# A change to a kernel

A Trainium2 kernel in raw Bass. Each change is traced through the code before it is run; then its result is given, and at the end why.

## The inputs

From the reference program:

~~~python
D_MODEL = 1024
BATCH = 1
SEQ = 256
DEPTH = 1
MLA_HEADS = 8
MLA_Q_RANK = 384
MLA_KV_RANK = 256
MLA_NOPE_DIM = 128
MLA_ROPE_DIM = 64
MLA_V_DIM = D_MODEL // MLA_HEADS
ROPE_THETA = 10000.0
Q_BLOCK = 128
DIL_GROUPS = ((128, 1), (512, 4), (2048, 16))
DIL_HEADS = 8
DIL_HEAD_DIM = D_MODEL // DIL_HEADS
N_DIL_HEADS = len(DIL_GROUPS) * DIL_HEADS
REL_BUCKETS = 32
REL_MAX_DIST = 1024
N_EXPERTS = 16
EC_CAPACITY_FACTOR = 2
D_FF_EXPERT = 2 * D_MODEL
N_BRANCHES = 2
NORM_EPS = 1e-6
NEG_INF = -1e30
COLS_DIL = len(DIL_GROUPS) * 3 * DIL_HEADS * DIL_HEAD_DIM
SPLIT_SIZES = (MLA_Q_RANK, MLA_KV_RANK, MLA_ROPE_DIM, COLS_DIL, N_BRANCHES * D_MODEL)
D_IN = sum(SPLIT_SIZES)
DEPTH_2 = 2
N_MIXERS = 2
N_SSD_LAYERS = (DEPTH_2 + N_MIXERS - 1) // N_MIXERS
N_LRU_LAYERS = DEPTH_2 // N_MIXERS
SSD_EXPAND = 2
SSD_D_INNER = SSD_EXPAND * D_MODEL
SSD_HEADDIM = 64
SSD_HEADS = SSD_D_INNER // SSD_HEADDIM
SSD_GROUPS = 4
SSD_HPG = SSD_HEADS // SSD_GROUPS
SSD_D_STATE = 128
def setup_inputs(seed=0):
    out = dict(first_inputs(seed))
    for name, value in second_inputs(seed + 1).items():
        if name != "x":
            out[name + "_2"] = value
    return out
def setup_inputs(seed=0):
    import zlib
    import numpy as np
    out = dict(_drawn_inputs(seed))
    spreads = {}
    factors = {'g_norm_mix': 6.433,
     'g_q_lat': 8.0,
     'g_kv_lat': 8.0,
     'g_norm_ffn': 3.61,
     'ssd_conv_b_2': 3.615,
     'lru_b_in_2': 2.698,
     'lru_conv_b_2': 2.911,
     'lru_b_gx_2': 26.328,
     'lru_b_ga_2': 46.653,
     'lru_b_out_2': 3.82,
     'ffn_conv_b_2': 4.27}
    for name, (base, spread) in spreads.items():
        noise = np.random.default_rng([zlib.crc32(name.encode()), seed]).standard_normal(out[name].shape)
        drawn = base * np.exp(spread * noise) if base else spread * noise
        out[name] = __import__('jax').numpy.asarray(drawn.astype(out[name].dtype))
    for name, factor in factors.items():
        out[name] = (out[name] * factor).astype(out[name].dtype)
    return out
~~~

## The kernel

This version passes the check below. Parts that the changes do not touch are left out, as marked.

~~~python
from contextlib import ExitStack
import concourse.bass as bass
from concourse import mybir
F32 = mybir.dt.float32
BF16 = mybir.dt.bfloat16
I32 = mybir.dt.int32
ALU = mybir.AluOpType
ACT = mybir.ActivationFunctionType
AX = mybir.AxisListType
P = 128
T = 256
TC = T // P
D = 1024
KD = D // P
EPS = 1e-6
NEG = -1e30
Q_RANK, KV_RANK = 384, 256
HEADS, NOPE, ROPE = 8, 128, 64
GROUPS = 3
N_EXP, CAP = 16, 32
COL_KV = Q_RANK
COL_DIL = Q_RANK + KV_RANK + ROPE
COL_GATE = COL_DIL + GROUPS * 3 * D
# ... lines 24 to 29 stand in the diff
PI_3 = TWO_PI - PI_1 - PI_2
ROUND = 12582912.0
# ... lines 32 to 49 left out
def column_map():
    at, pieces, tile = {}, [], 0
    for group in ROW_TILES:
        p = 0
        for name, rows in group:
# ... lines 55 to 64 left out
    return at, pieces, tile
COL, PIECES, N_TILES = column_map()
# ... lines 67 to 79 stand in the diff
LOOPED = ("ffn0", "ffn1")
def early_stream():
    out = ["ada"] * 4 + ["mla_in"] * 2 + ["gates", "uq", "uq", "ukv"] + ["gates"] * 3
# ... lines 83 to 87 left out
def ada_after(j):
    if j < 4:
        return 4 + j
    return 3 + j if 5 <= j <= 8 else None
class Stream:
    def __init__(self):
        self.pos, self.slots, self.need, self.frees, self.incs, self.first = {}, {}, {}, {}, {}, {}
        loads, last = [0] * RING_MOE, [-1] * RING_MOE
        def put(name, phys, p, dmas=1):
            for d in (self.pos, self.slots, self.need, self.frees, self.incs):
                d.setdefault(name, [])
            loads[phys] += dmas
            self.first.setdefault(name, p)
            self.pos[name].append(p)
            self.slots[name].append(phys)
            self.need[name].append(16 * loads[phys])
            self.frees[name].append(last[phys] + 1)
            self.incs[name].append(1)
            last[phys] = p
# ... lines 107 to 144 left out
def proj_done(sems, used, t):
# ... lines 146 to 148 left out
    return sems["pj_ps"], sum(not x[3] for x in A_TILES[:t + 1])
# ... lines 150 to 174 left out
        done += {"mix1": 1, "final": 0}.get(name, chunks)
    return out
# ... lines 177 to 184 stand in the diff
        "h2t_ps", "h2t_ready", "diag_ready", "selb_ps", "sel_ready", "gi_in", "gi_ps", "gi_ready",
        "comb_ready", "xg_ps", "xe_ev", "sg_done", "hd_done", "ht_ps", "ht_ev", "ye_a", "ye_b", "y_ps", "y_acc",
# ... lines 187 to 193 left out
def program(nc, A, out):
    with ExitStack() as ctx:
# ... lines 196 to 198 left out
        slot_in = [ctx.enter_context(nc.semaphore(f"slot_in{i}")) for i in range(RING_MOE)]
        used = ctx.enter_context(nc.semaphore("used"))
        arena = sb("arena", RING_MOE * SLOT + N_MISC)
        const = sb("const", N_CONST)
        cols = sb("cols", N_TILES * P)
        xT_ = sb("xT", KD * T)
        hT_ = sb("hT", KD * T)
        so_ = sb("so", 2 * KD * T)
        stdt = sb("std", T)
        rstd = sb("rstd", T)
        tiny = sb("tiny", 720)
        zb = sb("zb", P, BF16)
        PS = ctx.enter_context(nc.psum_tensor("PS", [P, 8, 512], F32))
        def cst(name):
            a, n = CONST[name]
# ... lines 214 to 220 stand in the diff
        def slot(i, k, n, base=0):
            return arena[:, i * SLOT + base:i * SLOT + base + k * n].rearrange("p (k n) -> p k n", n=n)
        def view(tile, at, k, n):
            return tile[:, at:at + k * n].rearrange("p (k n) -> p k n", n=n)
        mod = tiny[:, 0:48]
        A1, A2, condT = tiny[:, 48:56], tiny[:, 56:64], tiny[:, 64:72]
# ... lines 227 to 233 stand in the diff
        lam_c, lam_a, lam_b, lam_d = (tiny[:, 656 + 16 * i:666 + 16 * i] for i in range(4))
        S4, S6, S8, MISC = 4 * SLOT, 6 * SLOT, 8 * SLOT, RING_MOE * SLOT
        KG = (T, 64, 16)
# ... lines 237 to 243 stand in the diff
        dq = [view(arena, S6 + 1536 * g, 2, T) for g in range(GROUPS)]
        dk = [view(arena, S6 + 1536 * g + 512, 2, T) for g in range(GROUPS)]
        dv = [view(arena, S6 + 1536 * g + 1024, 2, 256) for g in range(GROUPS)]
        prob = [view(arena, S8 + 1024 * i, 2, 512) for i in range(2)]
# ... lines 248 to 251 left out
        dist, delta = view(arena, S8 + 8 * T, 2, T), view(arena, S8 + 10 * T, 2, T)
        qhl = arena[:, S8 + 12 * T:S8 + 12 * T + 4]
        cq_raw, ckv_raw = view(arena, S8, 3, T), view(arena, S8 + 768, 2, T)
        kpe_raw, qpe_raw = arena[:, S8 + 1280:S8 + 1536], view(arena, S8 + 1536, 4, T)
# ... lines 256 to 263 stand in the diff
        cosT, sinT, ropet = (arena[:, MISC + 6368 + T * i:MISC + 6624 + T * i] for i in range(3))
        mtmp = [arena[:, MISC + 7136 + T * i:MISC + 7392 + T * i] for i in range(2)]
        wr = view(arena, MISC + 7648, 8, 32)
# ... lines 267 to 293 left out
        back = "p (r a l) -> p l a r"
        def by_class(ap):
            return ap.rearrange(perm, l=16, a=4, r=4)
        def by_class_out(ap):
            return ap.rearrange("p (r a l) -> p r a l", l=16, a=4, r=4)
# ... lines 299 to 304 left out
        w_ada, w_in = krows(A["w_ada"][0]), krows(A["w_in"][0])
        w_uq, w_ukv, w_out = krows(A["w_uq"][0]), krows(A["w_ukv"][0]), krows(A["w_out"][0])
# ... lines 307 to 316 left out
        def row_piece(name, r0, tile, p, n):
            a = A[name]
            return rows[p:p + n, tile, :], bass.AP(a.tensor, a.offset + r0 * P, [[P, n], [1, P]])
        block = ctx.enter_context(nc.Block())
        @block.sync
        def _(sp):
            def load(name, j, dst, src):
                if ST.frees[name][j]:
                    sp.wait_ge(used, ST.frees[name][j])
                sp.dma_start(dst, src).then_inc(slot_in[ST.slots[name][j]], 16)
            def at(name, j, k, n, base=0):
                return slot(ST.slots[name][j], k, n, base)
            def load_ada(j):
                g, jj = j // 4, j % 4
                load("ada", j, at("ada", j, 2, 2048), w_ada[:, 2 * jj:2 * jj + 2, 2048 * g:2048 * g + 2048])
            def load_gates(j):
                load("gates", j, at("gates", j, 8, 512), w_in[:, :, COL_GATE + 512 * j:COL_GATE + 512 * j + 512])
            def load_dil(j):
                for half in range(2):
                    q, i = (2 * j + half) // 9, (2 * j + half) % 9
                    panel = 3 * (i // 2) + i % 2 if i < 6 else 3 * (i - 6) + 2
                    c = COL_DIL + panel * D + 256 * q
# ... lines 339 to 346 stand in the diff
            small(alog, bass.AP(A["ssd_a_log_2"].tensor, 0, [[0, P], [1, SSD_H]]))
            for hh in range(2):
                with nc.allow_non_contiguous_dma(reason="16 values a partition"):
                    sp.dma_start(dskip[64 * hh:64 * hh + 64, :],
                                  bass.AP(A["ssd_d_2"].tensor, hh, [[0, 64], [2, 16]])
# ... lines 352 to 371 stand in the diff
                    src = (w_gate, w_up)[j // 4][:, bass.ds(e, 1), 2 * (j % 4):2 * (j % 4) + 2, :].rearrange("p o k n -> p (o k) n")
                    dst = slot(si, 2, 2048)
                else:
# ... lines 375 to 387 stand in the diff
                expert_panel(0, q, q)
            with sp.Fori(0, 5) as i:
                for v in range(36):
                    sp.wait_ge(used, 36 * i + p0 + v + 1)
                    expert_panel(3 * i + (9 + v) // 12, (9 + v) % 12, v % RING_MOE)
            for q in range(N_PANELS - 3, N_PANELS):
                sp.wait_ge(used, p0 + q - RING_MOE + 1)
# ... lines 395 to 402 left out
            def ffn_stream(name, layer):
                up, down = krows(A["ffn_w_up_2"][layer]), krows(A["ffn_w_down_2"][layer])
                q0 = ST.first[name]
                def part(i, j):
# ... lines 407 to 410 left out
                    else:
                        sp.dma_start(slot(TAIL_SLOT[j], 4, D), down[:, bass.ds(4 * b - 4, 4), :]).then_inc(slot_in[TAIL_SLOT[j]], 16)
                for j in (0, 1, 3, 4, 5):
                    if ST.frees[name][j]:
                        sp.wait_ge(used, ST.frees[name][j])
                    part(0, j)
                with sp.Fori(1, 4) as i:
                    for j in range(6):
                        sp.wait_ge(used, q0 + 6 * i + j - 5)
                        part(i, j)
                sp.wait_ge(used, q0 + 19)
                sp.dma_start(slot(TAIL_SLOT[0], 4, D), down[:, 28:32, :]).then_inc(slot_in[TAIL_SLOT[0]], 16)
# ... lines 423 to 427 left out
            sp.dma_start(slot(g, NL, P, NL * P), lru_ga).then_inc(slot_in[g], 16)
# ... lines 429 to 432 left out
            for c in range(TC):
                sp.wait_ge(s["out_ev"], 4 * c + 4)
                sp.dma_start(out[0, c * P:(c + 1) * P, :], xout[:, c, :]).then_inc(s["out_stored"], 16)
            sp.wait_ge(s["out_stored"], 16 * TC)
# ... lines 437 to 448 left out
                    pool.memset(pads[:, :, 0:3], 0.0).then_inc(s["pads_zero"], 1)
# ... lines 450 to 463 stand in the diff
                    ins = act.activation(cols[:, P * t:P * t + n], PS[:, b, P * (t % 4):P * (t % 4) + n], ACT.Copy)
                ins.then_inc(s["cols_ready"], 1)
            act.wait_ge(s["rows_t"], 1)
            cols_copy(0, [0])
            act.wait_ge(s["cols_ready"], 1)
            act.activation(condT, cols[:, COL["c"]:COL["c"] + 8], ACT.Silu).then_inc(s["cond_ready"], 1)
            for b in range(4):
                act.wait_ge(s["x_t"], b + 1)
                act.activation(xT_[:, 512 * b:512 * b + 512], PS[:, 2 + b, :], ACT.Copy).then_inc(s["x_ready"], 1)
            def squares(name, src, ready, dst=sq, bias_col=None):
                for p in range((NORM[name][1] + 1) // 2):
# ... lines 475 to 480 left out
                    else:
                        for u in range(n):
                            c = bias_col + 2 * p + u
                            ins = act.activation(dst[:, 2 * p + u, :], src(p, n)[:, u, :], ACT.Square,
                                                 bias=cols[:, c:c + 1])
                    ins.then_inc(s["sq_ready"], 1)
            def root(name):
                i, _, width, _ = NORM[name]
                act.wait_ge(s["ss_ps"], i + 1)
                if i:
                    act.wait_ge(s["rstd_ready"], i)
                act.activation(stdt[:, :], PS[:, norm_bank(name), 0:T], ACT.Sqrt, bias=eps,
                               scale=1.0 / width).then_inc(s["std_ready"], 1)
            def norm_act(name, src, ready, first=(), bias_col=None):
                for sem, v in first:
                    act.wait_ge(s[sem], v)
                act.wait_ge(s["ss_ps"], NORM[name][0])
# ... lines 498 to 505 left out
            act.wait_ge(s["rope_ready"], 2)
            act.activation(sinT, ropet, ACT.Sin).then_inc(s["rope_ready"], 1)
            act.activation(cosT, half_turn, ACT.Sin).then_inc(s["rope_ready"], 1)
            def ada_row(g):
                act.wait_ge(used, ST.pos["ada"][4 * g + 3] + 1)
                act.activation(arow, PS[:, 7 if g else 6, :], ACT.Copy).then_inc(s["ada_row"], 1)
# ... lines 512 to 520 stand in the diff
            act.wait_ge(s["pos_done"], 1)
            act.wait_ge(s["rope_ready"], 4)
            for t in range(3):
                evac(t, cq_raw[:, t, :])
# ... lines 525 to 531 stand in the diff
            root("lat_q")
            evac(7, gaT[:, 1, :])
# ... lines 534 to 543 stand in the diff
            for h in range(HEADS):
                evac(22 + h, kn[:, h, :])
            for i in range(4):
# ... lines 547 to 552 stand in the diff
                if 2 <= a < 8:
                    act.wait_ge(s["pt_ps"], a - 1)
                for c in range(TC):
                    src = PS[:, 2 * (a % 2), T * c:T * c + T] if a < 8 else prob[a % 2][:, c, :]
                    act.activation(prob[a % 2][:, c, 0:w], src, ACT.Exp,
                                   bias=nmx[:, a % 2, c:c + 1], scale=MLA_SCALE if a < 8 else 1.0,
                                   accum_out=den[:, a % 2, c:c + 1]).then_inc(s["p_exp"], 1)
            def pt_copy(a):
# ... lines 561 to 563 left out
                if a < 8:
                    act.activation(probT[a % 2][:, 0:512], PS[:, 2 * (a % 2) + 1, :], ACT.Copy).then_inc(s["pt_ev"], 1)
                else:
                    for b in range(2):
                        act.activation(probT[a % 2][:, 512 * b:512 * b + 512], PS[:, 2 * (a % 2) + b, :],
                                       ACT.Copy).then_inc(s["pt_ev"], 1)
            for a in range(HEADS + 2):
# ... lines 571 to 575 left out
                if a >= 2:
                    act.wait_ge(s["o_ps"], a - 1)
                    act.activation(oaT[:, a - 2, :], PS[:, 2 * (a % 2) + 1, 0:T], ACT.Copy).then_inc(s["o_ev"], 1)
            act.wait_ge(s["pj_ev"], DIL_0)
# ... lines 580 to 609 left out
            for k in range(KD):
                act.wait_ge(s["h2_part"], k // 2 + 1)
                act.activation(hT[:, k, :], hT[:, k, :], ACT.Identity, bias=mod[:, 24 + k:25 + k],
                               scale=A2[:, k:k + 1]).then_inc(s["h_ready"], 1)
# ... lines 614 to 698 left out
            for t in range(NL):
                act.wait_ge(*tile_done(s, used, "ly_ps", ["lru_in"], t))
                c = COL["lru_b_in_2"] + t
                act.activation(yb[:, t, :], PS[:, t % 4, 0:T], ACT.Gelu_apprx_tanh,
                               bias=cols[:, c:c + 1]).then_inc(s["ly_ready"], 1)
            for t in range(NL, 2 * NL):
# ... lines 705 to 708 left out
                act.activation(pads[:, t % 4, 3:3 + T], PS[:, t % 4, 0:T], ACT.Identity,
                               bias=cols[:, c:c + 1]).then_inc(s["ly_ready"], 1)
            for h in range(NL):
                act.wait_ge(*tile_done(s, used, "lg_gate_ps", ["lru_g"], h))
                for half, (dst, b) in enumerate(((gx, "lru_b_gx_2"), (ga, "lru_b_ga_2"))):
                    act.activation(dst[:, h, :], PS[:, h % 4, T * half:T * half + T], ACT.Sigmoid,
                                   bias=cols[:, COL[b] + h:COL[b] + h + 1]).then_inc(s["lsig"], 1)
# ... lines 716 to 735 left out
        def _(pe):
# ... lines 737 to 748 left out
            def square_sum(name, src):
# ... lines 750 to 755 left out
                mm.then_inc(s["ss_ps"], 1)
            def norm_pe(name):
                pe.wait_ge(s["std_ready"], NORM[name][0])
                square_sum(name, sq)
            def rows_turn(b, tiles):
                for t in tiles:
                    n = used_rows(t)
                    mm = pe.transpose(PS[:, b, P * (t % 4):P * (t % 4) + n], rows[0:n, t, :], ident[0:n, 0:n])
                mm.then_inc(s["rows_t"], 1)
            pe.wait_ge(s["const_loaded"], 16)
            pe.wait_ge(s["early_loaded"], 16 * EARLY)
# ... lines 767 to 775 left out
            def ada_rows(j):
                g, jj = j // 4, j % 4
                arrived("ada", j)
                if jj == 0 and g:
                    pe.wait_ge(s["mod_ready"], 2 if g == 1 else 3)
# ... lines 781 to 788 left out
            def ada_turn(g):
                pe.wait_ge(s["ada_row"], g + 1)
                for n in range(4):
                    mm = pe.transpose(PS[:, 7, P * n:P * n + P], arow[:, P * n:P * n + P], ident)
# ... lines 793 to 798 stand in the diff
            def proj(t, dst, pairs, each=None):
# ... lines 800 to 802 left out
                if t >= 3:
                    pe.wait_ge(s["pj_ev"], t - 2)
                dsts = dst if isinstance(dst, list) else [dst]
# ... lines 806 to 812 stand in the diff
                else:
                    mm.then_inc(s["pj_ps"], 1)
            def pbank(t, n=T):
                return PS[:, 4 + t % 3, 0:n]
# ... lines 817 to 828 stand in the diff
                proj(t, pbank(t), [(w[:, k, P * (i % 4):P * (i % 4) + P], hT[:, k, :]) for k in range(KD)])
            gate_tile(6)
            pe.wait_ge(s["pj_ev"], 6)
            pe.wait_ge(s["cols_ready"], 1)
            pe.matmul(PS[:, 0, 0:T], rot, kpe_raw, start=True, stop=True).then_inc(s["rot_ps"], 1)
            square_sum("lat_q", sq)
            gate_tile(7)
            pe.wait_ge(s["mod_ready"], 1)
            for k in range(2):
                pe.wait_ge(s["sq_ready"], PIECE0["lat_kv"] + 1)
                mm = pe.matmul(PS[:, 7, 0:T], ones, sq[:, 4 + k, :], start=(k == 0), stop=(k == 1))
# ... lines 840 to 848 stand in the diff
                w = slot(ST.slots["uq"][j], 3, 768)
# ... lines 850 to 855 left out
            def turn_rope(r):
                pe.wait_ge(s["pj_ev"], 10 + 6 * ((r - 1) // 2) + 4 + (r - 1) % 2 + 1)
                pe.wait_ge(s["rope_tmp"], r - 1)
                pe.matmul(PS[:, r % 2, 0:T], rot, qpe_raw[:, r - 1, :], start=True, stop=True
                          ).then_inc(s["rot_ps"], 1)
            pe.wait_ge(s["h_ready"], 1 + 5)
            w = slot(ST.slots["ukv"][0], 2, 2048)
            for t in range(22, 34):
                if t < 30:
                    proj(t, pbank(t), [(w[:, k, T * (t - 22):T * (t - 22) + P], ckvn[:, k, :]) for k in range(2)])
                else:
                    c, g = (t - 30) // 2, (t - 30) % 2
# ... lines 868 to 879 stand in the diff
                r = slice(64 * (a % 2), 64 * (a % 2) + 64)
                for c in range(TC):
                    q, dst = slice(P * c, P * c + P), PS[:, 2 * (a % 2), T * c:T * c + T]
# ... lines 883 to 900 left out
            pe.wait_ge(s["rope_out"], 5)
            pe.wait_ge(s["rope_tmp"], 5)
            pe.wait_ge(s["pj_ev"], 34)
            pe.wait_ge(s["cols_ready"], 3)
            pe.wait_ge(s["std_ready"], 3)
# ... lines 906 to 1287 left out
        def _(dve):
# ... lines 1289 to 1293 left out
            def ts(o, i, a, b, f, g=None):
                if g is None:
                    return dve.tensor_scalar(o, i, a, None, f)
                return dve.tensor_scalar(o, i, a, b, f, g)
# ... lines 1298 to 1301 left out
            def rms(name):
                i = NORM[name][0]
                dve.wait_ge(s["std_ready"], i + 1)
                dve.reciprocal(rstd[:, :], stdt[:, :]).then_inc(s["rstd_ready"], 1)
                dve.wait_ge(s["rstd_ready"], i + 1)
            pc = "pos_chain"
            dve.wait_ge(s["const_loaded"], 16)
# ... lines 1309 to 1315 left out
            ts(ropet, ang, PI_LIM, -PI_LIM, ALU.min, ALU.max).then_inc(s["rope_ready"], 1)
# ... lines 1317 to 1319 left out
            ts(half_turn, half_turn, PI_LIM, -PI_LIM, ALU.min, ALU.max).then_inc(s["rope_ready"], 1)
# ... lines 1321 to 1337 left out
            tt(sq, xT, rstd[:, :].rearrange("p (o t) -> p o t", o=1).broadcast_to([P, KD, T]),
               ALU.mult).then_inc(s["h_ready"], 1)
# ... lines 1340 to 1346 stand in the diff
                    dve.tensor_copy(bucket[r, c, T:T + 64], bucket[r, c, P * c + 64 * half:P * c + 64 * half + 64])
                link(pc, stt(fold_tmp, dmask[:, c, T + P:512], 0.0, bucket[:, c, P * c:P * c + P], ALU.is_equal,
                             ALU.mult))
# ... lines 1350 to 1372 stand in the diff
                        else:
                            ins = ts(o, hot, value, None, ALU.mult)
                    at += KG[g]
# ... lines 1376 to 1385 stand in the diff
                for h in range(h0, h0 + 4):
                    ins = tt(bias[h][:, :, T + 64:T + P], bias[h][:, :, T:T + 64], dmask[:, :, T + 64:T + P], ALU.add)
                link("bias_fold", ins)
# ... lines 1389 to 1395 stand in the diff
                b0 = COL["b_ada"] + 16 * g
                tt(mod[:, 16 * g:16 * g + 16].rearrange("p (q n) -> p q n", n=4), src,
                   cols[:, b0:b0 + 16].rearrange("p (q n) -> p q n", n=4), ALU.add).then_inc(s["mod_ready"], 1)
            def gain(dst, g, at, done):
                dve.wait_ge(s["mod_ready"], done)
                stt(dst, mod[:, at:at + 8], 1.0, cols[:, COL[g]:COL[g] + 8], ALU.add, ALU.mult
                    ).then_inc(s["mod_ready"], 1)
# ... lines 1403 to 1408 stand in the diff
                for sem, v in wait:
                    dve.wait_ge(s[sem], v)
                rms(name)
                for k in range(chunks):
                    stt(dst(k), src(k), gain(k), rstd[:, :], ALU.mult, ALU.mult).then_inc(s["h_ready"], 1)
            for n in range(6):
                bias_add(n)
            def rope(r, raw, dst):
                dve.wait_ge(s["rot_ps"], r + 1)
                if r == 0:
                    dve.wait_ge(s["rope_ready"], 4)
                tt(ropet, PS[:, r % 2, 0:T], sinT, ALU.mult).then_inc(s["rope_tmp"], 1)
                link("mix_tmp", tt(dst, raw, cosT, ALU.mult))
                dve.wait_ge(s["rope_tmp"], r + 1)
                tt(dst, dst, ropet, ALU.add).then_inc(s["rope_out"], 1)
                dve.wait_ge(s["rope_out"], r + 1)
# ... lines 1425 to 1435 left out
            def max_part(a):
                p = prob[a % 2]
                dve.wait_ge(s["s_ps"], a + 1)
                if a < 8:
                    dve.tensor_reduce(mx[:, a % 2, :], PS[:, 2 * (a % 2), :].rearrange("p (c t) -> p c t", t=T), AX.X,
                                      ALU.max).then_inc(s["s_read"], 1)
                    dve.wait_ge(s["s_read"], a + 1)
                    ts(nmx[:, a % 2, :], mx[:, a % 2, :], -MLA_SCALE, None, ALU.mult).then_inc(s["nmx_ready"], 1)
# ... lines 1444 to 1447 left out
                ins.then_inc(s["s_read"], 1)
                dve.wait_ge(s["s_read"], a + 1)
                link("max_chain", dve.tensor_reduce(mx[:, a % 2, :], p, AX.X, ALU.max))
                ts(nmx[:, a % 2, :], mx[:, a % 2, :], -1.0, None, ALU.mult).then_inc(s["nmx_ready"], 1)
# ... lines 1452 to 1459 left out
            for a in range(HEADS + 1):
                if a:
                    norm_part(a - 1)
                if a < HEADS:
# ... lines 1464 to 1470 stand in the diff
            dve.wait_ge(s["g_ready"], 2)
            tt(oaT, oaT, gaT, ALU.mult).then_inc(s["oa_gated"], 1)
            dve.wait_ge(s["oa_gated"], 1)
            def mix(a):
# ... lines 1475 to 1478 left out
                tt(tmp, PS[:, 2 * (a % 2), 0:T], gbT[:, h, :], ALU.mult).then_inc(s["o_read"], 1)
# ... lines 1480 to 1486 stand in the diff
                max_part(a0 + 1)
                norm_part(a0)
                norm_part(a0 + 1)
                if q < 2:
                    for n in range(step, step + 6):
                        bias_add(n)
                    modulation(q + 1)
# ... lines 1494 to 1500 stand in the diff
                    gain(A2, "g_norm_ffn", 32, 4)
                    bias_fold(4)
            for k in range(KD):
                dve.wait_ge(s["x1_ps"], k // 2 + 1)
                stt(xT[:, k, :], PS[:, 4 + k // 2, T * (k % 2):T * (k % 2) + T], mod[:, 16 + k:17 + k], xT[:, k, :],
                    ALU.mult, ALU.add).then_inc(s["x_new"], 1)
            dve.wait_ge(s["h_ready"], NORM["ffn1"][3])
            rms("ffn1")
            both = rstd[:, :].rearrange("p (o t) -> p o t", o=1).broadcast_to([P, 2, T])
            for p in range(4):
                dve.wait_ge(s["x_new"], 2 * p + 2)
                tt(hT[:, 2 * p:2 * p + 2, :], xT[:, 2 * p:2 * p + 2, :], both, ALU.mult).then_inc(s["h2_part"], 1)
# ... lines 1513 to 1515 left out
            ts(rmx, rrec, -1.0, None, ALU.mult).then_inc(s["nrmx_ready"], 1)
# ... lines 1517 to 1724 left out
            for h0 in range(0, NL, LRU_GROUP):
                for h in range(h0, h0 + LRU_GROUP):
# ... lines 1727 to 1729 left out
                    stt(lt[:, h, :], ga[:, h, :], 1.0, lt[:, h, :], ALU.add, ALU.mult).then_inc(s["lb_chain"], 1)
                for h in range(h0, h0 + LRU_GROUP):
                    dve.wait_ge(s["lb_sqrt"], h + 1)
                    link("mix_tmp", tt(gx[:, h, :], gx[:, h, :], lt[:, h, :], ALU.mult))
                    dve.tensor_tensor_scan(ga[:, h, :], la[:, h, :], gx[:, h, :], 0.0, ALU.mult,
                                           ALU.add).then_inc(s["lh_ready"], 1)
# ... lines 1736 to 1743 left out
def shape_constants():
    import numpy as np
    c = np.zeros((P, N_CONST), np.float32)
    r = np.arange(P)
    def put(name, v):
        a, n = CONST[name]
        c[:, a:a + n] = v
    put("ident", np.eye(P))
    put("tri", r[:, None] <= r[None, :])
    put("ones", 1.0)
    put("after", r[:, None] > r[None, :])
    m = np.zeros((P, P), np.float32)
    for j in range(P):
        if j % 64 < 32:
            m[j + 32, j] = -1.0
        else:
            m[j - 32, j] = 1.0
    put("rot", m)
    put("iota", np.arange(T)[None, :])
    f = np.float32(10000.0) ** (-np.arange(0, 64, 2, dtype=np.float32) / np.float32(64))
# ... lines 1764 to 1769 stand in the diff
    mask = np.full((P, 2, 512), NEG, np.float32)
    for ch in range(2):
        q = 128 * ch + r
        near = np.abs(token[None, :] - token[q][:, None]) <= 64
        mask[:, ch, 0:T][near] = 0.0
        own = q
        mask[:, ch, T:T + P][(own[:, None] // 64) == (own[None, :] // 64)] = 0.0
        mask[:, ch, T + P:512][(own[:, None] // 16) == (own[None, :] // 16)] = 0.0
    return c, mask.reshape(P, 1024)
_INS = ["x", "c", "positions", "w_ada", "b_ada", "g_norm_mix", "w_in", "g_q_lat", "g_kv_lat", "w_uq", "w_ukv",
        "rel_bias", "w_out", "g_norm_ffn", "w_router", "w_gate", "w_up", "w_down", "g_final", "norm_mix_pre_2",
        "norm_mix_post_2", "norm_ffn_pre_2", "norm_ffn_post_2", "ssd_w_in_2", "ssd_conv_w_2", "ssd_conv_b_2",
        "ssd_dt_bias_2", "ssd_a_log_2", "ssd_d_2", "ssd_norm_2", "ssd_w_out_2", "lru_w_in_2", "lru_b_in_2",
        "lru_conv_w_2", "lru_conv_b_2", "lru_w_gx_2", "lru_b_gx_2", "lru_w_ga_2", "lru_b_ga_2", "lru_lambda_2",
        "lru_w_out_2", "lru_b_out_2", "ffn_w_up_2", "ffn_conv_w_2", "ffn_conv_b_2", "ffn_w_down_2"]
def kernel(**inputs):
# ... lines 1786 to 1791 left out
    def give(name, a):
        a = _np.ascontiguousarray(a)
        arrays[f"in_{name}_dram"] = a
        args[name] = nc.dram_tensor(f"in_{name}_dram", a.shape, _mybir.dt.from_np(a.dtype), kind="ExternalInput").ap()
    for name in _INS:
        give(name, inputs[name])
    for name, a in zip(("shape_const", "dil_mask"), shape_constants()):
        give(name, a)
    out = nc.dram_tensor("out_0_dram", (1, T, D), F32, kind="ExternalOutput").ap()
    program(nc, args, out)
    r = _run(nc, [arrays], core_ids=[0])
    return r.results[0]["out_0_dram"]
~~~

## The check

Each version is built for the chip and then run in the instruction-level simulator with its race detector on. The run must end, and the outputs must be finite and agree with the reference within bounds. A version can fail by a data race, a semaphore race, a deadlock, NaN or inf, wrong values, a read of memory that it has not written, or a refusal by the build. The simulator fills memory that was never written with NaN and refuses most reads of bytes that still belong to an earlier tile.

## Change 1, to the kernel above

~~~diff
--- before.py
+++ after.py
@@ -24,6 +24,8 @@
 MLA_SCALE = (NOPE + ROPE) ** -0.5
 DIL_SCALE = 128.0 ** -0.5
 BUCKETS = 32
+BUCKET_IDS = [b for b in range(BUCKETS) if b != BUCKETS // 2]
+N_BUCKETS = len(BUCKET_IDS)
 BUCKET_STARTS = (15, 27, 50, 91, 166, 305, 559)
 TWO_PI = 6.283185307179586
 PI_1, PI_2 = 6.28125, 0.0019350051879882812
@@ -67,13 +69,13 @@
 EARLY = len(ROW_TILES[0])
 CONST = {"ident": (0, 128), "tri": (128, 128), "ones": (256, 128), "after": (384, 128),
          "rot": (512, 128), "iota": (640, 256), "freq": (896, 1), "eps": (897, 1), "token": (898, 1),
-         "same_expert": (899, 16)}
-N_CONST = 915
+         "same_expert": (899, 16), "bucket_row": (915, 1)}
+N_CONST = 916
 RING_A, RING_MOE, RING_TAIL = 4, 9, 6
 SLOT = 4096
 MOE_SLOT = (4, 5, 1, 2, 6, 7, 8, 3, 0)
 TAIL_SLOT = (2, 3, 0, 4, 5, 1)
-N_MISC = 8690
+N_MISC = 8688
 N_PANELS = 12 * N_EXP
 TAIL = [("ssd_z", 4), ("ssd_dt", 1), ("ssd_x", 6), ("ssd_out", 4), ("ffn0", 25), ("lru_in", 5),
         ("lru_g", 1), ("lru_out", 3), ("ffn1", 25)]
@@ -177,8 +179,8 @@
 NORM = norm_list()
 SEMS = ["x_loaded", "pos_loaded", "bias_in", "const_loaded", "early_loaded", "small_loaded", "router_in",
         "rows_t", "cols_ready", "x_t", "x_ready", "cond_ready", "ada_row", "ada_col", "mod_ready",
-        "pos_chain", "rope_ready", "pos_done", "bias_hot", "bias_dve", "bias_fold", "sq_ready", "ss_ps",
-        "std_ready", "rstd_ready", "h_ready", "h1_ready", "pj_ps", "pj_ev", "rot_ps", "rope_tmp", "rope_out",
+        "pos_chain", "rope_ready", "pos_done", "bias_hot", "bias_dve", "bias_fold", "near_ready", "far_t", "far_bt", "far_ps", "far_hot", "far_out", "far_ready", "sq_ready", "ss_ps",
+        "std_ready", "rstd_ready", "h_ready", "h1_act", "h1_dve", "pj_ps", "pj_ev", "rot_ps", "rope_tmp", "rope_out",
         "s_ps", "s_read", "max_chain", "nmx_ready", "p_exp", "rden_ready", "p_norm", "pt_ps", "pt_ev",
         "o_ps", "o_ev", "o_read", "g_ready", "oa_gated", "mix_tmp", "mix_ready", "x1_ps", "x_new", "h2_part",
         "wr_zero", "lgt_ps", "lgt_ev", "lg_ps", "rt_chain", "nrmx_ready", "lg_exp", "aff_ready", "aft_ps",
@@ -214,7 +216,8 @@
             return const[:, a:a + n]
         ident, ones, tri, after, rot = (cst(n) for n in ("ident", "ones", "tri", "after", "rot"))
         tri_ones = const[:, 128:384]
-        iota, freq, eps, token, same_expert = (cst(n) for n in ("iota", "freq", "eps", "token", "same_expert"))
+        iota, freq, eps, token, same_expert, bucket_row = (
+            cst(n) for n in ("iota", "freq", "eps", "token", "same_expert", "bucket_row"))
         sq_, oa_ = so_[:, 0:KD * T], so_[:, KD * T:2 * KD * T]
         xT, hT, sq, oaT = (t.rearrange("p (k t) -> p k t", t=T) for t in (xT_[:, :], hT_[:, :], sq_, oa_))
         mixT = sq
@@ -227,7 +230,7 @@
         mx, nmx, den, rden = (view(tiny, 80 + 8 * i, 2, 2) for i in range(4))
         rmx, rsum, rrec = tiny[:, 112:114], tiny[:, 114:116], tiny[:, 116:118]
         lg, aff = (view(tiny, 128 + 32 * i, 2, 16) for i in range(2))
-        entry = [tiny[:, 192 + 32 * u:192 + 32 * u + GROUPS * HEADS] for u in range(2)]
+        table4 = tiny[:, 192:200]
         dskip = tiny[:, 256:272]
         dtb, alog = tiny[:, 272:304], tiny[:, 304:336]
         dt_, da, dts, dtz, dtw = (view(tiny, 336 + 64 * i, 2, 32) for i in range(5))
@@ -237,7 +240,7 @@
         KC = sum(KG)
         bias = [view(arena, S4 + 1024 * h, 2, 512) for h in range(HEADS)]
         xtok = view(arena, S6, 2, D)
-        rows = view(arena, S6 + 4096, N_TILES, P)
+        rows = view(arena, MISC, N_TILES, P)
         qn, kn = view(arena, S6, 8, T), view(arena, S6 + 2048, 8, T)
         qpe, kpe = view(arena, S6 + 4096, 4, T), arena[:, S6 + 5120:S6 + 5376]
         gaT = view(arena, S6 + 5376, 8, T)
@@ -256,8 +259,13 @@
         cqn, ckvn = view(arena, S8 + 2560, 3, T), view(arena, S8 + 3328, 2, T)
         vm = view(sq_, 0, 2, D)
         gbT = view(arena, MISC, 8, T)
-        bucket, *onehot = (view(arena, MISC + 2048 + 2 * KC * i, 2, KC) for i in range(3))
-        fold_tmp = arena[:, MISC + 2048 + 4 * KC:MISC + 2048 + 4 * KC + P]
+        bucket = view(arena, MISC + 2048, 2, KC)
+        onehot = [view(arena, MISC + 2720 + 640 * i, 2, T + 64) for i in range(2)]
+        fold_tmp = arena[:, MISC + 3360:MISC + 3360 + P]
+        far_hot = view(arena, MISC + 1024, 4, T)
+        far_bucket = arena[0:16, MISC + 7904:MISC + 8160]
+        far_bias = arena[:, MISC + 8160:MISC + 8416]
+        far = far_bias.rearrange("p (c j h) -> p c h j", c=TC, h=HEADS)
         table = arena[:, MISC + 4064:MISC + 4832]
         dmask = view(arena, MISC + 4832, 2, 512)
         arow = arena[:, MISC + 5856:MISC + 6368]
@@ -339,8 +347,15 @@
                     load("dil", j, at("dil", j, 8, 256, 2048 * half), w_in[:, :, c:c + 256])
             def small(dst, src):
                 sp.dma_start(dst, src).then_inc(s["small_loaded"], 16)
+            sp.dma_start(const[:, :], A["shape_const"]).then_inc(s["const_loaded"], 16)
+            for piece in PIECES[:EARLY]:
+                sp.dma_start(*row_piece(*piece)).then_inc(s["early_loaded"], 16)
             for j in range(4):
                 load_ada(j)
+            load("mla_in", 0, at("mla_in", 0, 8, Q_RANK), w_in[:, :, 0:Q_RANK])
+            load("mla_in", 1, at("mla_in", 1, 8, 320), w_in[:, :, COL_KV:COL_DIL])
+            load_gates(0)
+            load("uq", 0, at("uq", 0, 3, 768), w_uq[:, :, 0:768])
             for piece in PIECES[EARLY:]:
                 small(*row_piece(*piece))
             small(dtb, bass.AP(A["ssd_dt_bias_2"].tensor, 0, [[0, P], [1, SSD_H]]))
@@ -352,20 +367,10 @@
                                   ).then_inc(s["small_loaded"], 16)
             with nc.allow_non_contiguous_dma(reason="16 values a row"):
                 sp.dma_start(wr[:, :, 0:N_EXP], w_router).then_inc(s["router_in"], 16)
-            load("mla_in", 0, at("mla_in", 0, 8, Q_RANK), w_in[:, :, 0:Q_RANK])
-            load("mla_in", 1, at("mla_in", 1, 8, 320), w_in[:, :, COL_KV:COL_DIL])
-            load_gates(0)
-            for j in range(2):
-                load("uq", j, at("uq", j, 3, 768), w_uq[:, :, 768 * j:768 * j + 768])
+            load("uq", 1, at("uq", 1, 3, 768), w_uq[:, :, 768:1536])
             load("ukv", 0, at("ukv", 0, 2, 2048), w_ukv[:, :, :])
             for j in range(1, 4):
                 load_gates(j)
-            for j in range(18):
-                load_dil(j)
-                if ada_after(j) is not None:
-                    load_ada(ada_after(j))
-            for j in range(2):
-                load("out", j, at("out", j, 4, D), w_out[:, 4 * j:4 * j + 4, :])
             def expert_panel(e, j, r):
                 si = MOE_SLOT[r]
                 if j < 8:
@@ -375,13 +380,22 @@
                     src = w_down[:, bass.ds(4 * e + j - 8, 1), :, :].rearrange("p o k n -> p (o k) n")
                     dst = slot(si, 4, D)
                 sp.dma_start(dst, src).then_inc(slot_in[si], 16)
+            for j in range(18):
+                load_dil(j)
+                if ada_after(j) is not None:
+                    load_ada(ada_after(j))
+                if j == 13:
+                    sp.wait_ge(s["s_read"], 12)
+                    expert_panel(0, 0, 0)
+            for j in range(2):
+                load("out", j, at("out", j, 4, D), w_out[:, 4 * j:4 * j + 4, :])
             p0 = ST.first["moe"]
-            for q in range(RING_MOE):
+            for q in range(1, RING_MOE):
                 phys = MOE_SLOT[q]
                 if phys < RING_A:
                     sp.wait_ge(used, ST.moe_frees[q])
-                elif phys < 6:
-                    sp.wait_ge(s["s_read"], 12 + 4 * (phys - 4))
+                elif phys == 5:
+                    sp.wait_ge(s["s_read"], 16)
                 else:
                     sp.wait_ge(s["o_ps"], 16)
                     sp.wait_ge(s["oa_gated"], 1)
@@ -450,14 +464,14 @@
         @block.scalar
         def _(act):
             act.dma_start(posi, bass.AP(A["positions"].tensor, 0, [[0, P], [1, T]])).then_inc(s["pos_loaded"], 16)
-            for piece in PIECES[:EARLY]:
-                act.dma_start(*row_piece(*piece)).then_inc(s["early_loaded"], 16)
-            act.dma_start(const[:, :], A["shape_const"]).then_inc(s["const_loaded"], 16)
             for c in range(TC):
                 act.dma_start(xtok[:, c, :], A["x"][0, c * P:(c + 1) * P, :]).then_inc(s["x_loaded"], 16)
             act.dma_start(dmask.rearrange("p a b -> p (a b)"), A["dil_mask"]).then_inc(s["bias_in"], 16)
             act.dma_start(table, bass.AP(A["rel_bias"].tensor, 0, [[0, P], [1, BUCKETS * GROUPS * HEADS]])
                           ).then_inc(s["bias_in"], 16)
+            for j in range(4):
+                act.dma_start(table4[32 * j:32 * j + 32, :],
+                              A["rel_bias"][:, 2 * HEADS:3 * HEADS]).then_inc(s["bias_in"], 16)
             def cols_copy(b, tiles):
                 for t in tiles:
                     n = used_rows(t)
@@ -512,9 +526,9 @@
             ada_row(0)
             act.wait_ge(s["mod_ready"], 2)
             act.wait_ge(s["h_ready"], 1)
-            for k in range(KD):
+            for k in range(0, KD, 2):
                 act.activation(by_class_out(hT[:, k, :]), by_class(sq[:, k, :]), ACT.Identity,
-                               bias=mod[:, k:k + 1], scale=A1[:, k:k + 1]).then_inc(s["h1_ready"], 1)
+                               bias=mod[:, k:k + 1], scale=A1[:, k:k + 1]).then_inc(s["h1_act"], 1)
             def evac(t, dst, n=T):
                 act.wait_ge(*proj_done(s, used, t))
                 act.activation(dst, PS[:, 4 + t % 3, 0:n], ACT.Copy).then_inc(s["pj_ev"], 1)
@@ -525,7 +539,8 @@
             for t in range(3, 5):
                 evac(t, ckv_raw[:, t - 3, :])
             evac(5, kpe_raw)
-            act.wait_ge(s["h1_ready"], 8)
+            act.wait_ge(s["h1_act"], 4)
+            act.wait_ge(s["h1_dve"], 4)
             squares("lat_q", lambda p, n: cq_raw[:, 2 * p:2 * p + n, :], lambda p: ("pj_ev", min(3, 2 * p + 2)))
             squares("lat_kv", lambda p, n: ckv_raw, lambda p: ("pj_ev", 5), sq[:, 4:6, :])
             evac(6, gaT[:, 0, :])
@@ -534,10 +549,8 @@
             root("lat_kv")
             evac(8, gaT[:, 2, :])
             evac(9, gaT[:, 3, :])
-            act.wait_ge(s["rows_t"], 2)
-            cols_copy(1, range(1, 4))
-            act.wait_ge(s["rows_t"], 3)
-            cols_copy(2, range(4, N_TILES))
+            act.wait_ge(s["far_out"], 1)
+            act.activation(far_bias, PS[:, 2, 0:T], ACT.Copy).then_inc(s["far_ready"], 1)
             for t in range(12):
                 j, u = t // 6, t % 6
                 evac(10 + t, qn[:, 4 * j + u, :] if u < 4 else qpe_raw[:, 2 * j + u - 4, :])
@@ -547,6 +560,10 @@
                 evac(30 + i, vm[:, i // 2, 512 * (i % 2):512 * (i % 2) + 512], 512)
             for i in range(4):
                 evac(34 + i, gaT[:, 4 + i, :])
+            act.wait_ge(s["rows_t"], 2)
+            cols_copy(2, range(1, 4))
+            act.wait_ge(s["rows_t"], 3)
+            cols_copy(3, range(4, N_TILES))
             def exps(a):
                 w = T if a < 8 else 512
                 act.wait_ge(s["nmx_ready"], a + 1)
@@ -793,6 +810,11 @@
                 mm.then_inc(s["ada_col"], 1)
             pe.wait_ge(s["cond_ready"], 1)
             for j in range(4):
+                if j == 3:
+                    pe.wait_ge(s["near_ready"], 1)
+                    for c in range(TC):
+                        mm = pe.transpose(PS[0:16, 2, P * c:P * c + P], bucket[:, c, T + 64:KC], ident)
+                    mm.then_inc(s["far_t"], 1)
                 ada_rows(j)
             pe.wait_ge(s["std_ready"], 1)
             ada_turn(0)
@@ -806,7 +828,7 @@
                 n = len(pairs) // len(dsts)
                 for i, (l, r) in enumerate(pairs):
                     if each:
-                        pe.wait_ge(s[each], i + 1)
+                        pe.wait_ge(s[each[i % 2]], i // 2 + 1)
                     mm = pe.matmul(dsts[i // n], l, r, start=(i % n == 0), stop=(i % n == n - 1))
                 if is_last:
                     mm.then_inc(used, ST.incs[name][j])
@@ -817,12 +839,30 @@
             w = slot(ST.slots["mla_in"][0], 8, Q_RANK)
             for t in range(3):
                 proj(t, pbank(t), [(w[:, k, P * t:P * t + P], hT[:, k, :]) for k in range(KD)],
-                     None if t else "h1_ready")
+                     None if t else ("h1_act", "h1_dve"))
+                if t == 0:
+                    pe.wait_ge(s["far_bt"], 1)
+                    pe.wait_ge(s["cols_ready"], 1)
+                    for m in range(4):
+                        mm = pe.matmul(PS[:, m // 2, T * (m % 2):T * (m % 2) + T],
+                                       ident[0:16, 4 * m:4 * m + 4].rearrange("p (j o) -> p j o", o=1
+                                                                              ).broadcast_to([16, 4, 32]),
+                                       far_bucket, start=True, stop=True)
+                        if m % 2:
+                            mm.then_inc(s["far_ps"], 1)
             w = slot(ST.slots["mla_in"][1], 8, 320)
             for t in range(3, 5):
                 proj(t, pbank(t), [(w[:, k, P * (t - 3):P * (t - 3) + P], hT[:, k, :]) for k in range(KD)])
             proj(5, [PS[64 * r:64 * r + 64, 6, 0:T] for r in range(2)],
                  [(w[:, k, 256:320], hT[:, k, :]) for r in range(2) for k in range(KD)])
+            pe.wait_ge(s["far_hot"], 2)
+            for c in range(TC):
+                for j in range(16):
+                    r = slice(32 * (j % 4), 32 * (j % 4) + 32)
+                    at = P * c + HEADS * j
+                    mm = pe.matmul(PS[:, 2, at:at + HEADS], far_hot[r, j // 4, P * c:P * c + P], table4[r, :],
+                                   start=True, stop=True)
+            mm.then_inc(s["far_out"], 1)
             def gate_tile(t):
                 i = t - 6 if t < 10 else t - 30
                 w = slot(ST.slots["gates"][i // 4], 8, 512)
@@ -840,9 +880,6 @@
             mm.then_inc(s["ss_ps"], 1)
             gate_tile(8)
             gate_tile(9)
-            pe.wait_ge(s["small_loaded"], 16 * (len(PIECES) - EARLY + 4))
-            rows_turn(1, range(1, 4))
-            rows_turn(2, range(4, N_TILES))
             pe.wait_ge(s["h_ready"], 1 + 3)
             for t in range(10, 22):
                 j, u = (t - 10) // 6, (t - 10) % 6
@@ -868,12 +905,16 @@
                     proj(t, pbank(t, 512),
                          [(ckvn[:, k, P * c:P * c + P],
                            w[:, k, :].rearrange("p (h c) -> p h c", c=T)[:, 4 * g:4 * g + 4, P:T]) for k in range(2)])
-                if t == 23:
-                    pe.wait_ge(s["cols_ready"], 2)
                 if t in (24, 26, 28, 30):
                     turn_rope((t - 24) // 2 + 1)
             for t in range(34, 38):
                 gate_tile(t)
+                if t == 34:
+                    pe.wait_ge(s["small_loaded"], 16 * (len(PIECES) - EARLY + 4))
+                    pe.wait_ge(s["far_ready"], 1)
+                    rows_turn(2, range(1, 4))
+                    pe.wait_ge(s["std_ready"], 2)
+                    rows_turn(3, range(4, N_TILES))
             def mla_scores(a):
                 if a >= 2:
                     pe.wait_ge(s["p_exp"], 2 * a - 2)
@@ -1340,7 +1381,7 @@
             for start in BUCKET_STARTS:
                 link(pc, stt(near, dist, float(start), near, ALU.is_ge, ALU.add))
             dve.memset(tiny[:, 118:119], 0.0).then_inc(s["pos_done"], 1)
-            dve.wait_ge(s["bias_in"], 32)
+            dve.wait_ge(s["bias_in"], 96)
             for c in range(TC):
                 for half in range(2):
                     r = slice(64 * half, 64 * half + 64)
@@ -1350,23 +1391,24 @@
                 link(pc, dve.tensor_reduce(bucket[:, c, T + 64:KC], fold_tmp.rearrange("p (b j) -> p j b", j=16),
                                            AX.X, ALU.add))
             def bias_hot(n):
-                b = n % BUCKETS
-                dve.tensor_copy(entry[n % 2], table[:, b * (GROUPS * HEADS):(b + 1) * (GROUPS * HEADS)])
-                ts(onehot[n % 2], bucket, iota[:, b:b + 1], None, ALU.is_equal).then_inc(s["bias_hot"], 1)
+                b = BUCKET_IDS[n % N_BUCKETS]
+                ts(onehot[n % 2], bucket[:, :, 0:T + 64], iota[:, b:b + 1], None, ALU.is_equal
+                   ).then_inc(s["bias_hot"], 1)
             def bias_add(n, part=None):
-                h0, u = 4 * (n // BUCKETS), n % 2
+                h0, u, b = 4 * (n // N_BUCKETS), n % 2, BUCKET_IDS[n % N_BUCKETS]
                 if part != 1:
                     dve.wait_ge(s["bias_dve"], n)
-                    if n < 2 * BUCKETS - 1:
+                    if n < 2 * N_BUCKETS - 1:
                         bias_hot(n + 1)
                     dve.wait_ge(s["bias_hot"], n + 1)
                 heads = range(h0, h0 + 4) if part is None else range(h0 + 2 * part, h0 + 2 * part + 2)
                 at = 0
-                for g in range(GROUPS):
+                for g in range(2):
                     for h in heads:
                         o, hot = bias[h][:, :, at:at + KG[g]], onehot[u][:, :, at:at + KG[g]]
-                        value = entry[u][:, g * HEADS + h:g * HEADS + h + 1]
-                        if n % BUCKETS:
+                        c = b * GROUPS * HEADS + g * HEADS + h
+                        value = table[:, c:c + 1]
+                        if n % N_BUCKETS:
                             ins = stt(o, hot, value, o, ALU.mult, ALU.add)
                         elif g == 0:
                             ins = stt(o, hot, value, dmask[:, :, 0:T], ALU.mult, ALU.add)
@@ -1376,10 +1418,11 @@
                 if part != 0:
                     ins.then_inc(s["bias_dve"], 1)
             def bias_fold(h0):
-                dve.wait_ge(s["bias_dve"], BUCKETS * (h0 // 4 + 1))
+                dve.wait_ge(s["bias_dve"], N_BUCKETS * (h0 // 4 + 1))
+                dve.wait_ge(s["far_ready"], 1)
                 for h in range(h0, h0 + 4):
                     for c in range(TC):
-                        third = bias[h][:, c, T + 64:KC].rearrange("p (o j) -> p o j", o=1).broadcast_to([P, 8, 16])
+                        third = far[:, c, h, :].rearrange("p (o j) -> p o j", o=1).broadcast_to([P, 8, 16])
                         ins = tt(bias[h][:, c, T + P:512].rearrange("p (b j) -> p b j", j=16),
                                  dmask[:, c, T + P:512].rearrange("p (b j) -> p b j", j=16), third, ALU.add)
                 link("bias_fold", ins)
@@ -1389,7 +1432,10 @@
                 for h in range(h0, h0 + 4):
                     ins = tt(bias[h][:, :, T:T + 64], bias[h][:, :, T:T + 64], dmask[:, :, T:T + 64], ALU.add)
                 link("bias_fold", ins)
+            dve.memset(tiny[:, 119:120], 0.0).then_inc(s["near_ready"], 1)
             bias_hot(0)
+            dve.wait_ge(s["far_t"], 1)
+            dve.tensor_copy(far_bucket, PS[0:16, 2, 0:T]).then_inc(s["far_bt"], 1)
             def modulation(g):
                 dve.wait_ge(s["ada_col"], g + 1)
                 src = PS[:, 7, :].rearrange("p (n q r) -> p q n r", n=4, r=32)[:, :, :, 0]
@@ -1403,6 +1449,14 @@
             dve.wait_ge(s["cols_ready"], 1)
             modulation(0)
             gain(A1, "g_norm_mix", 8, 1)
+            dve.wait_ge(s["mod_ready"], 2)
+            for k in range(1, KD, 2):
+                ts(by_class_out(hT[:, k, :]), by_class(sq[:, k, :]), A1[:, k:k + 1], mod[:, k:k + 1], ALU.mult,
+                   ALU.add).then_inc(s["h1_dve"], 1)
+            for i in range(2):
+                dve.wait_ge(s["far_ps"], i + 1)
+                ts(far_hot[:, 2 * i:2 * i + 2, :], PS[:, i, :].rearrange("p (m t) -> p m t", t=T), bucket_row, None,
+                   ALU.is_equal).then_inc(s["far_hot"], 1)
             def norm_dve(name, src, dst, gain, wait=()):
                 i, chunks, width, base = NORM[name]
                 dve.wait_ge(s["h_ready"], base)
@@ -1464,7 +1518,7 @@
                     bias_add(16 + a, 0)
                     max_part(a)
                     bias_add(16 + a, 1)
-            for n in range(24, BUCKETS):
+            for n in range(24, N_BUCKETS):
                 bias_add(n)
             bias_fold(0)
             dve.wait_ge(s["o_ev"], 8)
@@ -1480,7 +1534,7 @@
                 dve.wait_ge(s["o_read"], h + 1)
                 tt(by_time_out(mixT[:, h, :]), by_time(oaT[:, h, :]), by_time(tmp), ALU.add
                    ).then_inc(s["mix_ready"], 1)
-            step = BUCKETS
+            step = N_BUCKETS
             for q in range(4):
                 a0 = 8 + 2 * q
                 max_part(a0)
@@ -1494,7 +1548,7 @@
                 mix(a0)
                 mix(a0 + 1)
                 if q < 2:
-                    for n in range(step + 6, step + 16):
+                    for n in range(step + 6, step + 16 - q):
                         bias_add(n)
                     step += 16
                 if q == 1:
@@ -1764,6 +1818,7 @@
     put("freq", f.astype(np.float32)[r % 32][:, None])
     put("eps", EPS)
     put("token", r[:, None])
+    put("bucket_row", r[:, None] % 32)
     put("same_expert", r[:, None] % 32 == np.arange(16)[None, :])
     i = np.arange(T)
     token = 16 * (i % 16) + 4 * ((i % 64) // 16) + i // 64
~~~

### Trace

1. Hunks in order.
- Constants: `BUCKET_IDS` drops bucket 16 and `N_BUCKETS` is 31. `const` gains `bucket_row` at 915. `N_MISC` goes from 8690 to 8688.
- Semaphores: seven `near_`/`far_` names are new, and `h1_ready` splits into `h1_act` and `h1_dve`.
- Views: `table4` is tiny 192:200, `rows` moves to MISC, and `onehot` shrinks. `far_hot`, `far_bucket` and `far_bias` are new.
- Sync queue: const and early rows come first, small loads move later, and expert panel 0 is issued after dil 13.
- Scalar queue: four `table4` DMAs are added, `hT` is written for even k only, `far_bias` is evacuated, and the cols copies move to banks 2 and 3.
- PE: far transposes, replication and table matmuls use banks 0, 1 and 2. `rows_turn` moves to t == 34.
- Vector: `bias_in` is 96, groups are 2, the fold reads `far`, and odd k of `hT` is written here.

2. Space. The arena loses 2 floats and `const` gains 1, so the total falls by 4 bytes per partition. `tiny` is unchanged. The total does not grow. `far_bias` ends at 8416, below 8688. Users of the MISC tail stand in omitted lines.

3. Does `rows` at MISC meet `far_hot` at MISC+1024? `rows_turn(…, range(4, N_TILES))` writes one bank at `P * (t % 4)`, so N_TILES is at most 8 and `rows` ends at or before MISC+1024. `far_hot` covers 1024..2048 and `bucket` 2048..2720. `onehot` covers 2720..3360 and 3360..4000, and `table` starts at 4064. `fold_tmp` 3360..3488 shares `onehot[1]`, but its last reader is linked before `bias_hot(1)` on the same engine. `wr` ends at 7904, where `far_bucket` begins. The named views are clean.

4. Bucket count. Bucket 16 would need a positive direction with distance 0, which the integer positions exclude. Trips: 24..30 finish the first half at 31. At q=0, 31..36 and 37..46 run. At q=1, step is 47, so 47..52 and then `range(53, 62)` run. The total is 62 = 2*31, which `bias_fold(4)` waits for. `bias_hot(n+1)` stops at n=61. The shortened range and the fold count agree.

5. Far path values. `bucket[:, c, 320:336]` is transposed to [16,128] per chunk in bank 2, and the vector copy fills `far_bucket` [16,256]. The replication weights are `ident[0:16, 4m:4m+4]` broadcast to [16,4,32], so output partition 32u+o carries bucket row 4m+u. For m=0..3 the destinations are bank 0 halves, then bank 1 halves, with `far_ps` 1 and 2. `is_equal` with p % 32 gives the one-hot. For j=5, r is 32:64 and the middle index is 1, hence row 4+1. For j=15, the output column is 120..127, inside 128. `far` reads (c j h) as p c h j, which matches `P * c + HEADS * j + h`. `table4` holds columns 16..23 of all 32 buckets in each quadrant, and `bias_in` counts 2+4 DMAs = 96.

6. Are the far banks free? Bank 0 held tile 0 of rows, and `cols_ready` 1 is awaited. Bank 2 held x: the PE waits `near_ready`, and the vector queue signals it only after the normalised x (`h_ready`), which follows `std_ready`, after the scalar copies of x. Before the table matmuls reuse bank 2, `far_hot` 2 implies `far_bt`. The rope matmul on bank 0 also follows the `far_hot` 2 wait. `rows_turn(2)` waits `far_ready`, and `rows_turn(3)` waits `std_ready` 2, the latent-q root. Scores of head 1 write bank 2, and the printed `pe.wait_ge(s["cols_ready"], 3)` stands ahead of the attention stage. This closes the loss of the old t == 23 wait.

7. Do the 32 table matmuls collide among themselves? They have K=32 at partitions 0, 32, 64, 96 in turn, all into bank 2. The Trainium skill's PSUM page says different row tiles of one mode writing one bank × quadrant at the same time raise a collision on silicon, with 8 columns wide enough. No semaphore stands between j=0 and j=1. They are one engine's queue, and the TensorE page says matmuls start and complete in program order, but it also has row tiles overlap in time. Their columns are disjoint and each is its own `start=True`, `stop=True` group, so bit clearing cannot alter data. An address-based race detector sees no shared bytes. This is a real hazard on the chip, and stays open as the main risk in the check.

8. Deadlock walk. The PE at ada 3 waits `near_ready`. The vector queue needs only const, positions, `bias_in` and the first norm, whose sums must be issued before the ada loop because the PE waits `std_ready` directly after it. The vector queue then waits `far_t`, issued before ada 3. `far_bt` precedes `modulation(0)`. `proj(0)` needs 4 of each h1 count: i=0 → act 1, i=1 → dve 1, i=7 → dve 4. `far_ps` follows `proj(0)`, and `far_hot`, `far_out`, `far_ready` follow in that order. Scalar waits `far_out` after evac 9, and the PE issued it before gate tile 6. No cycle appears.

9. Split `hT`. Scalar takes even k and vector odd k, so their rows are disjoint. Vector reads `A1` after `mod_ready` 2. `sq` is overwritten by latent squares only after `h1_act` 4 and `h1_dve` 4. Both pointer scalars are fp32.

10. Early expert panel. The sync queue waits `s_read` 12 after dil 13. Scores a=8..11 need q=0 and q=1, halves up to 14, which is dil j=7, and ada loads up to 11 are already issued. Slot 4 holds bias heads 0..3, whose last reads are a=8..11, so 12 is exact. Panel 1 in slot 5 waits 16. The remaining loop starts at 1, so no panel is loaded twice.

11. Moved cols copies. Tile 0 has its own early count, and `modulation(0)` and `gain(A1)` wait only 1. Latent gains are consumed before the later copies; their map lines are left out. `rows` is read at t == 34 after the full `small_loaded` count, and scalar writes nothing printed to `gbT` before `rows_t` 3.

12. Weighing: counts, banks and buffers close. The riskiest new access is the row-tiled series into bank 2. It is ordered by the PE queue and disjoint in columns, and `far_hot` 2 before it and `far_out` after it guard it against other engines. The forecast is a pass, with a bank conflict as the chief alternative.

Verdict before the run: it passes the check (chance of passing: 66 in 100).

### Result

The version was refused by the build.

~~~text
AssertionError: matmul: the stationary operand (lhsT) lowers to [[916, 16], [1, 4], [0, 32]], which must be a [K, M] pattern with exactly one free dimension (got 3 dims including the partition dim); slice or rearrange lhsT so its free dims merge (the compiler back end: "RHS AP can only have one free dimension")
  line 1856, in kernel: program(nc, args, out)
  line 752, in program: @block.tensor
  line 847, in _: mm = pe.matmul(PS[:, m // 2, T * (m % 2):T * (m % 2) + T],
~~~

## Trying a fix

The message names the replication matmul that writes `PS[:, m // 2, ...]`. Its stationary operand is `ident[0:16, 4 * m:4 * m + 4]`, rearranged and broadcast to `[16, 4, 32]`. In `[[916, 16], [1, 4], [0, 32]]`, 916 is the row of `const` over 16 partitions, 4 columns step by 1, and 32 repeats step by 0. Those last two dims cannot merge, while one free dimension is required. Change 1 added this operand. A repair has to supply 128 stored weights a partition for each `m`, ready before the matmul. The upper half of `far_hot`, MISC+1536 to MISC+2048, has exactly 512 floats and is written only after `far_ps` 2, hence after all four reads, so it costs no memory. The table matmuls' `far_hot` slices and `table4[r, :]` already have one free dimension.

~~~diff
--- before.py
+++ after.py
@@ -265,4 +265,5 @@
         far_hot = view(arena, MISC + 1024, 4, T)
         far_bucket = arena[0:16, MISC + 7904:MISC + 8160]
+        far_rep = arena[0:16, MISC + 1536:MISC + 2048]
         far_bias = arena[:, MISC + 8160:MISC + 8416]
         far = far_bias.rearrange("p (c j h) -> p c h j", c=TC, h=HEADS)
@@ -842,10 +843,9 @@
                      None if t else ("h1_act", "h1_dve"))
                 if t == 0:
-                    pe.wait_ge(s["far_bt"], 1)
+                    pe.wait_ge(s["far_bt"], 2)
                     pe.wait_ge(s["cols_ready"], 1)
                     for m in range(4):
                         mm = pe.matmul(PS[:, m // 2, T * (m % 2):T * (m % 2) + T],
-                                       ident[0:16, 4 * m:4 * m + 4].rearrange("p (j o) -> p j o", o=1
-                                                                              ).broadcast_to([16, 4, 32]),
+                                       far_rep[:, P * m:P * m + P],
                                        far_bucket, start=True, stop=True)
                         if m % 2:
@@ -1435,4 +1435,7 @@
             dve.memset(tiny[:, 119:120], 0.0).then_inc(s["near_ready"], 1)
             bias_hot(0)
+            dve.tensor_copy(far_rep.rearrange("p (j o) -> p j o", o=32),
+                            ident[0:16, 0:16].rearrange("p (j o) -> p j o", o=1).broadcast_to([16, 16, 32])
+                            ).then_inc(s["far_bt"], 1)
             dve.wait_ge(s["far_t"], 1)
             dve.tensor_copy(far_bucket, PS[0:16, 2, 0:T]).then_inc(s["far_bt"], 1)
~~~

Column 32k+o of `far_rep` holds `ident` column k, so slice m gives output partition 32u+o bucket row 4m+u in one free dimension. Both vector copies count on `far_bt`, and the PE waits for 2. `far_ps` 2 guards the reuse, and `rows` ends by MISC+1024. No space is added. Left-out views in MISC could still overlap the early write, and the build refusal may have hidden a fault in the row-tiled table matmuls or the moved loads. Chance of passing: 70 in 100.

The patched version failed with a data race.

~~~text
PsumBankConflict: PSUM bank conflict (core 0): PE WRITE(PS) and the earlier PE WRITE(PS) both use PSUM bank 2, partitions 0-31, and nothing orders them: the earlier instruction is PE instruction #124 and engine PE is only synchronized with PE instructions through #91. PSUM collision: two Tensor Engine matmuls from different row tiles (stationary operands at SBUF partitions 0 and 32, tiling mode 32x128) write the same PSUM bank quadrant (partitions 0-127 and 0-127) without ordering. The PE array runs different row tiles of one tiling mode concurrently; on trn2 this is NRT error 1004 (PSUM_COLLISION) at 4 or more fp32 columns per matmul and silently wrong sums at 1-2 columns. Order the two with a semaphore wait, or put them on different banks. (neuron-cc's scheduler fences such pairs, in a pass concourse does not run; Tile serializes the accesses to each PSUM bank.)
[cut]
~~~

### A second try, on top of the first

The first fault is gone: the kernel now builds and runs, and the hazard that step 7 left open shows. The message reports bank 2 and stationary operands at partitions 0 and 32, in mode 32x128. Those belong to `far_hot[r, ...]` with j=0 and j=1, where `r` moves by 32 each turn. PE is synchronized only through #91, short of #124, so the queue alone orders the pair. Change 1 added this series. Every turn changes the row tile, while all 32 outputs share bank 2. A repair has to put a completion wait at each change of row tile. Grouping the matmuls by `j % 4` leaves three changes and keeps bank 2 and its single copy. The four replication matmuls all start at partition 0, so they need no wait. The message is cut.

~~~diff
--- before.py
+++ after.py
@@ -551,5 +551,5 @@
             evac(8, gaT[:, 2, :])
             evac(9, gaT[:, 3, :])
-            act.wait_ge(s["far_out"], 1)
+            act.wait_ge(s["far_out"], 4)
             act.activation(far_bias, PS[:, 2, 0:T], ACT.Copy).then_inc(s["far_ready"], 1)
             for t in range(12):
@@ -857,11 +857,14 @@
                  [(w[:, k, 256:320], hT[:, k, :]) for r in range(2) for k in range(KD)])
             pe.wait_ge(s["far_hot"], 2)
-            for c in range(TC):
-                for j in range(16):
-                    r = slice(32 * (j % 4), 32 * (j % 4) + 32)
-                    at = P * c + HEADS * j
-                    mm = pe.matmul(PS[:, 2, at:at + HEADS], far_hot[r, j // 4, P * c:P * c + P], table4[r, :],
-                                   start=True, stop=True)
-            mm.then_inc(s["far_out"], 1)
+            for u in range(4):
+                if u:
+                    pe.wait_ge(s["far_out"], u)
+                r = slice(32 * u, 32 * u + 32)
+                for c in range(TC):
+                    for j in range(u, 16, 4):
+                        at = P * c + HEADS * j
+                        mm = pe.matmul(PS[:, 2, at:at + HEADS], far_hot[r, j // 4, P * c:P * c + P],
+                                       table4[r, :], start=True, stop=True)
+                mm.then_inc(s["far_out"], 1)
             def gate_tile(t):
                 i = t - 6 if t < 10 else t - 30
~~~

Each group of eight matmuls stays in one row tile, and its last one raises `far_out` before the next group starts. The scalar queue waits for all 4, so its copy of bank 2 follows every group. The 32 outputs and their operands are the same as before. The waits depend only on earlier PE work, so they add no cycle. What remains is a later fault that this one stopped the run from reaching, such as a left-out use of the moved buffers. Chance of passing: 77 in 100.

The patched version passed the check.

The run confirms both repairs together: the build accepts `far_rep`, and the check finds no conflict in bank 2 or in the reused half of `far_hot`. It does not test either hunk alone, and the patched version was not run on a chip. The patch cures both faults. It orders the row tiles at three places and keeps the whole change. Both tries call their repair the only one, and that is too strict: the build asks only for one free dimension in each stationary operand, and storing the weights is one way to get it. Completion waits are one way to keep the row tiles apart, and different banks, which the message also names, are another. The printed code shows no other place to mend.

## Why change 1 failed

Two rules decide the case. The first comes from the build's message: the stationary operand is a [K, M] pattern with one free dimension. The two free dims here, of 4 and 32 elements, would merge only if the outer step equalled the inner step times its count. Here that product is 0 and the outer step is 1.

The second is in the Trainium skill's PSUM page: different row tiles may not access one PSUM bank at the same time, and software has to order them. Matmuls completing in program order is no such ordering, because row tiles overlap in time. Disjoint columns do not help either, since the collision is counted by bank × quadrant.

Before the change neither rule was touched here. The third group's bias was added on the vector engine from `entry` and `onehot`, with no matmul, so there was no stationary operand and no row tile. The broadcast in `bias_fold` was an operand of the vector engine, where this rule does not apply.

On a chip. The build refuses this version, so no program exists and nothing reaches a chip.

The trace in hindsight. Step 5 checked which bucket row each output partition receives, but not whether the operand's form is legal. Writing out its steps, 1 then 0, would have shown that they do not merge.

Steps 7 and 12 clash. Step 7 found the row-tile hazard and left it open, then step 12 called the series "ordered by the PE queue" and counted the banks as closed. Queue order was no closure, and the first try's run stopped on exactly this pair. Step 7 also expected little from a detector that compares addresses; the check compares bank, quadrant and row tile, so disjoint columns did not hide the pair. The patched version keeps bank 2, groups the matmuls by row tile and waits on `far_out` between groups.

The counts 96, 62 and 12 recount correctly.

To carry over. When a change feeds a matmul's stationary operand from a rearranged or broadcast view, write out its [step, count] pairs and check that the free dimensions merge into one. A broadcast nested inside a stepping dimension does not merge. When matmuls of different row tiles of one tiling mode write one quadrant of a PSUM bank, look for a completion wait or an explicit drain at each change of row tile, or give the row tiles different banks: queue order and disjoint columns replace none of these.
